# A change to a kernel

A Trainium2 kernel in raw Bass. Each change is traced through the code before it is run; then its result is given, and at the end why.

## The inputs

From the reference program:

~~~python
D_MODEL = 1024
BATCH = 1
SEQ = 512
DEPTH = 1
DEC_BATCH = 8
DEC_SEQ = 1
PAST_LEN = 512
PAGE_SIZE = 128
SSD_HEADS = 16
SSD_HEAD_DIM = 64
SSD_WIDTH = SSD_HEADS * SSD_HEAD_DIM
SSD_GROUPS = 2
SSD_STATE = 128
SSD_CONV = 4
SSD_CONV_DIM = SSD_WIDTH + 2 * SSD_GROUPS * SSD_STATE
SSD_CHUNK = 128
SC_WIDTH = 512
SC_CONV = 3
SB_HEADS = 8
SB_HEAD_DIM = 64
SB_WIDTH = SB_HEADS * SB_HEAD_DIM
SB_BLOCK = 128
SB_BIAS_INIT = -6.0
N_BRANCHES = 3
D_FF = 2816
EPS = 1e-6
IN_SPLITS = (N_BRANCHES * D_MODEL, SSD_WIDTH, SSD_CONV_DIM, SSD_HEADS,
             SC_WIDTH, SC_WIDTH, SC_WIDTH, SB_WIDTH, SB_WIDTH, SB_WIDTH)
IN_COLS = sum(IN_SPLITS)
kernel_name = "hybrid_ssd_shortconv_stickbreaking_macaron_step"
~~~

The reference program's inputs, by name, type and shape:

~~~text
x_prompt: float32 [1, 512, 1024]
x_sample: float32 [8, 1, 1024]
cache_sb_k: float32 [1, 40, 128, 8, 64]
cache_sb_v: float32 [1, 40, 128, 8, 64]
page_table: int32 [8, 4]
state_ssd: float32 [1, 8, 16, 64, 128]
state_ssd_conv: float32 [1, 8, 3, 1536]
state_sc_conv: float32 [1, 8, 2, 512]
ffn1_norm: float32 [1, 1024]
ffn1_w_gate: float32 [1, 1024, 2816]
ffn1_w_up: float32 [1, 1024, 2816]
ffn1_w_down: float32 [1, 2816, 1024]
mix_norm: float32 [1, 1024]
w_in: float32 [1, 1024, 8720]
gate_bias: float32 [1, 3072]
ssd_conv_w: float32 [1, 4, 1536]
ssd_conv_b: float32 [1, 1536]
ssd_dt_bias: float32 [1, 16]
ssd_a_log: float32 [1, 16]
ssd_d: float32 [1, 16]
ssd_norm: float32 [1, 1024]
sc_conv_w: float32 [1, 3, 512]
sb_q_norm: float32 [1, 64]
sb_k_norm: float32 [1, 64]
sb_logit_bias: float32 [1, 8]
w_proj_a: float32 [1, 1024, 1024]
w_proj_b: float32 [1, 512, 1024]
w_proj_c: float32 [1, 512, 1024]
w_out: float32 [1, 1024, 1024]
ffn2_norm: float32 [1, 1024]
ffn2_w_gate: float32 [1, 1024, 2816]
ffn2_w_up: float32 [1, 1024, 2816]
ffn2_w_down: float32 [1, 2816, 1024]
~~~

## The kernel

This version passes the check below. Parts that the changes do not touch are left out, as marked.

~~~python
from contextlib import ExitStack
import concourse.bass as bass
from concourse import mybir
F32 = mybir.dt.float32
F32R = mybir.dt.float32r
I32 = mybir.dt.int32
ALU = mybir.AluOpType
ACT = mybir.ActivationFunctionType
AX_X = mybir.AxisListType.X
ds = bass.ds
P = 128
D = 1024
NP = 512
NS = 8
T = NP + NS
HALF = T // 2
DT = D // P
# ... lines 18 to 20 left out
HD = 64
SB_HEADS = 8
SB_T = SB_HEADS * HD // P
PAGES = 4
SSD_HEADS = 16
SSD_T = SSD_HEADS * HD // P
GROUPS = 2
GT = SSD_T // GROUPS
CH = NP // P
XBC_T = SSD_T + 2 * GROUPS
SC_T = 4
# ... lines 32 to 45 left out
GATES = 3 * DT
G_PRE, G_K, G_V, G_POST = 2, NS, NS, 2
G_PREP = GATES - G_PRE - G_K - G_V - G_POST
G0_PREP = G_PRE + G_K
# ... lines 50 to 56 left out
U_GATE, O_GATE = U_ATT + 8 * SB_T, O_ATT + 8 * SB_T
# ... lines 58 to 71 left out
        self.sem, self.n = sem, n
    def now(self, i, k=0):
        return self.n * i + (self.n + k + 1)
    def before(self, i, k=0):
# ... lines 76 to 78 left out
        self.eng, self.sem, self.n, self.step = eng, sem, 0, 0
# ... lines 80 to 88 left out
def build(nc, ins, outs):
    ctx = ExitStack()
    with ctx:
        def sb(name, shape, dt=F32):
            return ctx.enter_context(nc.sbuf_tensor(name, shape, dt))
        def sem(name):
            return ctx.enter_context(nc.semaphore(name))
# ... lines 96 to 103 left out
        rstd = sb("rstd", [P, T])
# ... lines 105 to 111 left out
        after = sb("after", [P, P])
# ... lines 113 to 115 left out
        conv_w = sb("conv_w", [P, 5, XBC_T])
# ... lines 117 to 121 left out
        eps = sb("eps", [P, 1])
        one = sb("one", [P, 1])
        table = sb("table", [1, NS * PAGES], I32)
        ps = ctx.enter_context(nc.psum_tensor("ps", [P, 8, 512], F32))
        flat = ps[:, :, :].rearrange("p b c -> p (b c)")
        def plan(at, *tenants):
            made = []
            for name, shape, dt in tenants:
                size = 4
                for n in shape[1:]:
                    size *= n
                made.append(nc.alloc_sbuf_tensor_at(name, shape, dt, offset=arena_at + at))
                at += (size + 31) // 32 * 32
            assert at <= ARENA, (tenants[0][0], at, ARENA)
            return made + [at]
# ... lines 137 to 141 left out
        gates, end_gates = plan(after_x, ("gates", [P, GATE_SLOTS, T], F32))
        assert end_gates <= ARENA - 4 * T * 48
        zs, yc, yb, xb, qdec, dt_t, la_t, end_branch = plan(
            0, ("zs", [P, SSD_T, T], F32), ("yc", [P, SB_T, T], F32), ("yb", [P, SC_T, T], F32),
            ("xb", [P, XBC_T, 3 + T], F32), ("qdec", [P, SB_T, NS], F32), ("dt_t", [SSD_HEADS, T], F32),
            ("la_t", [SSD_HEADS, T], F32))
        ysq, ysum, _ = plan(4 * T * (SSD_T + SB_T + SC_T), ("ysq", [P, 2, T], F32), ("ysum", [P, GROUPS, T], F32))
        qr, kr, vr, qh, kh, v_tok, zb, lg, spl, strict, _ = plan(
# ... lines 150 to 152 left out
        pages, q_row, qb, zd, lgd, spd, end_sample = plan(
# ... lines 154 to 156 left out
        expand, _ = plan(end_sample - 4 * 3 * 256 - 4 * NS * 512, ("expand", [SSD_HEADS, SSD_T, P], F32))
        (bt, ct, dt_tok, la_tok, cs_tok, to_end, ch_dec, cs_t, sprev, scprev, cdec, ctmp, dtda, dtda_t, xdd, bc_row,
         _) = plan(
            end_sample, ("bt", [P, GROUPS, NP], F32), ("ct", [P, GROUPS, NP], F32),
            ("dt_tok", [P, CH, SSD_HEADS], F32), ("la_tok", [P, CH, SSD_HEADS], F32),
            ("cs_tok", [P, CH, SSD_HEADS], F32), ("to_end", [P, CH, SSD_HEADS], F32),
            ("ch_dec", [P, CH, SSD_HEADS], F32), ("cs_t", [SSD_HEADS, T], F32),
# ... lines 164 to 174 stand in the diff
        head_cs = la_t[:, 0:NP], dt_t[:, 0:NP]
        def x_tile(t):
            return xb[:, t, 0:NP]
        x_kept = nc.dram_tensor("x_kept", (P, DT, T), F32, kind="Internal").ap()
        bc_kept = nc.dram_tensor("bc_kept", (2 * GROUPS * NS, P), F32, kind="Internal").ap()
        q_kept = nc.dram_tensor("q_kept", (SB_T * NS, P), F32, kind="Internal").ap()
        gates_kept = nc.dram_tensor("gates_kept", (P, GATES, T), F32, kind="Internal").ap()
        row_e, row_s, row_l = sq[0:SSD_HEADS, :], sumsq[0:SSD_HEADS, :], cs_t[:, :]
        def acc(o):
            return ps[:, 2 * (o % 2):2 * (o % 2) + 2, 0:HALF]
        def halves(ap):
            return ap.rearrange("p (a b) -> p a b", a=2)
# ... lines 187 to 200 left out
        xg_ready = sem("xg_ready")
# ... lines 202 to 204 left out
        rms_ready = sem("rms_ready")
        rstd_ready = sem("rstd_ready")
        x_saved = sem("x_saved")
# ... lines 208 to 213 left out
        def signal(name, n):
            signals.append(Signal(sem(name), n))
            return signals[-1]
# ... lines 217 to 239 left out
        kq_ready = signal("kq_ready", SLOTS)
# ... lines 241 to 247 left out
        pvd_done = signal("pvd_done", SLOTS)
# ... lines 249 to 258 left out
        bc_landed = sem("bc_landed")
        prep_d = sem("prep_d")
        prep_a = sem("prep_a")
# ... lines 262 to 267 stand in the diff
        xs_turned = signal("xs_turned", 2)
        xd_ready = signal("xd_ready", 2)
        xde_ready = signal("xde_ready", 2)
        states_ready = signal("states_ready", 2)
        hin_ready = signal("hin_ready", 2)
        hfin_written = [sem("hfin_written0"), sem("hfin_written1")]
        head_cs_ready = signal("head_cs_ready", 4)
        cs_spread = signal("cs_spread", 4)
        seg_ready = signal("seg_ready", 4)
        decay_ready = signal("decay_ready", 4)
        ecs_ready = signal("ecs_ready", 4)
        csc_ready = signal("csc_ready", 4)
        g_ready = signal("g_ready", 4)
        y_summed = signal("y_summed", 2)
# ... lines 282 to 288 stand in the diff
        ysum_ready = sem("ysum_ready")
        ysum_spread = sem("ysum_spread")
        yroot_ready = sem("yroot_ready")
# ... lines 292 to 305 left out
        def load_unit(u0, step, src, kt):
            s = u0 % STAGES
            nc.sync.wait_ge(unit_split, u0 + 1 + step)
            nc.sync.dma_start(stage[:, s, 0:kt, :], src).then_inc(w_landed[s], 16)
# ... lines 310 to 346 left out
        def gates_stored(eng, count):
            for b in range(2):
                eng.wait_ge(gate_kept[b], 16 + 8 * count)
# ... lines 350 to 359 left out
        def branches_stored(eng):
            for written in state_written:
                eng.wait_ge(written, 16 * SC_T)
            eng.wait_ge(hfin_written[0], 16 * SSD_T)
# ... lines 364 to 368 left out
        def _(sp):
# ... lines 370 to 378 left out
            def ffn_loads(n, u_a, u_b):
# ... lines 380 to 385 left out
                with sp.Fori(0, 2) as i:
                    for j in range(12):
                        k0, kt = DOWN_K[j % 3]
# ... lines 389 to 396 stand in the diff
                    if j == 5:
                        sp.wait_ge(qk_normed.sem, qk_normed.now(t, 1))
                        sp.dma_start(outs["k_t"][:, ds(t, 1), :], kh[:, :].unsqueeze(1)).then_inc(kv_written, 16)
                        sp.dma_start(outs["v_t"][:, ds(t, 1), :], vr[:, :].unsqueeze(1)).then_inc(kv_written, 16)
# ... lines 401 to 427 left out
            sp.dma_start(sprev[:, :, :, :], ins["ssd_prev"]).then_inc(conv_in, 16)
            sp.dma_start(scprev[:, :, :, :], ins["sc_prev"]).then_inc(conv_in, 16)
# ... lines 430 to 442 left out
            def load_state(t):
# ... lines 444 to 447 left out
                sp.dma_start(state[:, k, :, :], state_ap(ins["state_ssd"], t)).then_inc(state_landed[k], 16)
            def load_bc(g):
                for k, dst in enumerate((bb, cbb)):
                    rows = bc_kept[(GROUPS * k + g) * NS:(GROUPS * k + g + 1) * NS, :]
                    sp.dma_start(dst[:, :, :].rearrange("p b n -> p (b n)"),
                                 rows.rearrange("b n -> (b n)").partition_broadcast(P)).then_inc(bc_landed, 16)
# ... lines 454 to 461 left out
            sp.dma_start(outs["ssd_conv_p"], xb[:, :, NP:NP + 3]).then_inc(out_written, 16)
            sp.dma_start(outs["ssd_conv_s"][:, :, 2, :], xb[:, :, 3 + NP:3 + T]).then_inc(out_written, 16)
            sp.wait_ge(conv_in, 32)
            sp.dma_start(outs["ssd_conv_s"][:, :, 0:2, :], sprev[:, :, 1:3, :]).then_inc(out_written, 16)
            sp.dma_start(outs["sc_conv_s"][:, :, 0, :], scprev[:, :, 1, :]).then_inc(out_written, 16)
            for t in range(SSD_T):
# ... lines 468 to 475 left out
                sp.dma_start(outs["ssd_p"][:, P * t:P * t + P], hin[:, CH, :]).then_inc(hfin_written[0], 16)
                sp.wait_ge(state_ready.sem, state_ready.now(0, t))
                sp.dma_start(state_ap(outs["ssd_s"], t), state[:, t % 2, :, :]).then_inc(state_written[t % 2], 16)
            wait_sctail(sp)
            sp.dma_start(outs["sc_conv_p"], sctail[:, :, 0:2]).then_inc(out_written, 16)
            sp.dma_start(outs["sc_conv_s"][:, :, 1, :], sctail[:, :, 2:2 + NS]).then_inc(out_written, 16)
# ... lines 482 to 487 left out
            sp.wait_ge(x_saved, 16)
            sp.dma_start(x[:, :, :], x_kept).then_inc(x_back, 16)
# ... lines 490 to 498 left out
        def _(act):
            link = Chain(act, act_step)
            act.sem_inc(unit_done, SPLITS)
            def square(n, k):
                if n:
                    act.wait_ge(xg_ready, n * DT + k + 1)
                else:
# ... lines 506 to 515 stand in the diff
                        m = j // 2
                        h = 2 * i + (2 * a + m)
# ... lines 518 to 524 stand in the diff
                            nc.scalar.activation(silu[:, :], silu[:, :], ACT.Silu).then_inc(silu_ready, 1)
                        else:
                            nc.scalar.activation(hid_hi[:, ds(h, 1), :], prod[:, :].unsqueeze(1), ACT.Copy
# ... lines 528 to 541 left out
            for name, tile in (("gate_b", gate_b[:, :]), ("conv_w", conv_w[:, :, :]), ("sc_w", sc_w[:, :, :]),
                               ("qk_g", qk_g[:, :]), ("ssd_cols", ssd_cols[:, :, :]), ("ssd_rows", ssd_rows[:, :]),
                               ("table", table[:, :])):
                act.dma_start(tile, ins[name]).then_inc(landed, 16)
            act.dma_start(sb_bias[:, :], ins["sb_bias"].partition_broadcast(P)).then_inc(landed, 16)
# ... lines 547 to 555 stand in the diff
                def rms_inverse(k, dst):
                    act.wait_ge(qk_summed.sem, qk_summed.now(t, k))
                    link(nc.scalar.activation(halves(dst), ps[:, 4 + 2 * k:6 + 2 * k, 0:HALF], ACT.Ln,
                                              bias=eps[:, 0:1], scale=1.0 / HD))
                    nc.scalar.activation(dst, dst, ACT.Exp, scale=-0.5).then_inc(qk_root.sem, 1)
                def softplus_log(e):
                    act.wait_ge(z_biased.sem, z_biased.now(t, e))
                    link(nc.scalar.activation(lg[:, e, :], zb[:, e, :], ACT.Abs))
                    link(nc.scalar.activation(lg[:, e, :], lg[:, e, :], ACT.Exp, scale=-1.0))
                    nc.scalar.activation(lg[:, e, :], lg[:, e, :], ACT.Ln, bias=one[:, 0:1]).then_inc(log_ready.sem, 1)
                def weights(e):
                    act.wait_ge(tail_taken.sem, tail_taken.now(t, e))
                    nc.scalar.activation(zb[:, e, :], zb[:, e, :], ACT.Exp).then_inc(w_exped.sem, 1)
# ... lines 569 to 598 left out
            link(nc.scalar.activation(lgd[:, :, :, :], lgd[:, :, :, :], ACT.Exp, scale=-1.0))
            nc.scalar.activation(lgd[:, :, :, :], lgd[:, :, :, :], ACT.Ln, bias=one[:, 0:1]).then_inc(lgd_ready, 1)
            act.wait_ge(prep_d, 1)
            link(nc.scalar.activation(row_e, dt_t[:, :], ACT.Abs))
            nc.scalar.activation(row_e, row_e, ACT.Exp, scale=-1.0).then_inc(prep_a, 1)
            nc.scalar.activation(ssd_rows[:, 1:2], ssd_rows[:, 1:2], ACT.Exp).then_inc(prep_a, 1)
            pass_gate(G0_PREP)
            act.wait_ge(prep_d, 2)
            nc.scalar.activation(row_l, row_s, ACT.Ln).then_inc(prep_a, 1)
            act.wait_ge(wd_raw, 1)
            nc.scalar.activation(zd[:, :, :, :], zd[:, :, :, :], ACT.Exp).then_inc(wd_ready, 1)
            pass_gate(G0_PREP + 1)
            act.wait_ge(prep_d, 3)
            nc.scalar.activation(dtda_t[:, 1, :], la_t[:, NP:T], ACT.Exp).then_inc(prep_a, 1)
            pass_gate(G0_PREP + 2)
            act.wait_ge(prep_d, 5)
            nc.scalar.activation(to_end[:, :, :], to_end[:, :, :], ACT.Exp).then_inc(prep_a, 1)
            nc.scalar.activation(ch_dec[:, :, :], flat[:, 7 * 512:7 * 512 + CH * SSD_HEADS].rearrange(
                "p (c h) -> p c h", c=CH), ACT.Exp).then_inc(prep_a, 1)
            pass_gate(G0_PREP + 3)
            for k in range(4):
# ... lines 620 to 626 stand in the diff
            def pick(t, e):
                h = 2 * t + e
                act.wait_ge(cs_spread.sem, cs_spread.now(0, h - 2))
                nc.scalar.activation(head_cs[e], cs_t[:, 0:NP], ACT.Copy, scale=ident[0:SSD_HEADS, h:h + 1]
                                     ).then_inc(head_cs_ready.sem, 1)
            def decays(t, e):
                act.wait_ge(seg_ready.sem, seg_ready.now(0, 2 * t + e))
                nc.scalar.activation(csc[:, e, :], ps[:, (6, 4)[e], :], ACT.Exp).then_inc(ecs_ready.sem, 1)
                nc.scalar.activation(gbuf[:, e, :], gbuf[:, e, :], ACT.Exp).then_inc(decay_ready.sem, 1)
            act.wait_ge(prep_d, 7)
            for e in range(2):
                pick(0, e)
            with act.Fori(0, NS // SLOTS) as i:
                for b in range(SLOTS):
                    pass_gate(G0_V + b, SLOTS * i)
                    act.wait_ge(conv_ready.sem, conv_ready.now(i, b))
                    nc.scalar.activation(xb[:, ds(SLOTS * i + b, 1), 0:NP], (sq, sumsq)[b % 2][:, 0:NP].unsqueeze(1),
# ... lines 644 to 650 left out
            for t in range(SSD_T):
# ... lines 652 to 656 left out
                if t < SSD_T - 1:
# ... lines 658 to 660 left out
                if t == GT:
                    act.wait_ge(out_written, 64)
                if t >= GT:
                    for n in range(2 * (t - GT), min(2 * (t - GT) + 2, SSD_T - 1)):
                        square_y(n)
            def split_y(first, src, n, tiles):
                act.wait_ge(yprod_ready, n + 1)
                nc.scalar.activation(y_hi[:, first:first + tiles, :], src, ACT.Copy).then_inc(yhi_ready, 1)
            post = (U_POST - (GATES - G_POST), O_POST - (GATES - G_POST))
            pass_gate(GATES - 2, first=post)
            square_y(SSD_T - 1)
# ... lines 672 to 682 stand in the diff
                slot = n % GATE_SLOTS
                act.wait_ge(gate_landed[slot], 16 * (n // GATE_SLOTS + 1))
                nc.scalar.activation(gates[:, slot, :], gates[:, slot, :], ACT.Sigmoid, bias=gate_b[:, column:column + 1]
                                     ).then_inc(gate_open, 1)
            for c in range(DT):
# ... lines 688 to 693 stand in the diff
            for c in range(DT):
                round_unit(U_MERGE_A + c + 1, 0, DT)
# ... lines 696 to 704 left out
        def _(dve):
# ... lines 706 to 708 left out
            nc.vector.memset(eps[:, :], EPS).then_inc(consts_set, 1)
# ... lines 710 to 714 left out
            def make_xg(c, n, count):
                nc.vector.tensor_scalar(xg_hi[:, c, :], x[:, c, :], norms[:, n, c:c + 1], None, ALU.mult
                                        ).then_inc(xg_hi_ready, 1)
                dve.wait_ge(xg_hi_ready, count + 1)
# ... lines 719 to 728 stand in the diff
                def turn(a, i):
                    for j in range(4):
                        m = j // 2
                        h = 2 * i + (2 * a + m)
# ... lines 733 to 739 stand in the diff
                        else:
                            dve.wait_ge(silu_ready, h + (1 + (n - 1) * FT))
                            link(nc.vector.tensor_tensor(silu[:, :], silu[:, :], rstd[:, :], ALU.mult))
                            wait_unit(dve, u, 4 * i)
                            nc.vector.tensor_tensor(halves(prod[:, :]), acc(o), halves(silu[:, :]), ALU.mult
                                                    ).then_inc(acc_read, 1)
                            dve.wait_ge(hid_hi_ready, h + (1 + (n - 1) * FT))
                            nc.vector.tensor_tensor(hid_lo[:, ds(h, 1), :], prod[:, :].unsqueeze(1),
# ... lines 748 to 754 left out
            def add_to_x(c, o, factor, n):
                nc.vector.scalar_tensor_tensor(halves(x[:, c, :]), acc(o), factor, halves(x[:, c, :]),
                                               ALU.mult, ALU.add).then_inc(acc_read, 1)
# ... lines 758 to 769 left out
                dve.wait_ge(x_landed[c], 16)
                make_xg(c, 0, c)
# ... lines 772 to 778 stand in the diff
            wait_unit(dve, U_DT)
            dve.wait_ge(x_saved, 16)
            nc.vector.tensor_tensor(halves(dt_t[:, :]), acc(O_DT)[0:SSD_HEADS], halves(rstd[0:SSD_HEADS, :]), ALU.mult
                                    ).then_inc(acc_read, 1)
            nc.vector.memset(xb[:, :, 0:3], 0.0)
            link(nc.vector.tensor_tensor(strict[:, :], upto[:, :], ident[:, :], ALU.subtract))
            with dve.Fori(0, SB_T) as t:
# ... lines 786 to 793 left out
                def take_x(j):
                    take(5 + j, xb[:, ds(3 * t + j, 1), 3:3 + T].rearrange("p o (a b) -> p (o a) b", a=2))
                def bias_z(e):
                    dve.wait_ge(scored.sem, scored.now(t, e))
                    nc.vector.tensor_scalar(zb[:, e, :], flat[:, 2048:2048 + SCORES],
                                            sb_bias[:, ds(2 * t + e, 1)], None, ALU.add).then_inc(z_biased.sem, 1)
# ... lines 800 to 857 left out
                nc.vector.tensor_copy(yc[:, ds(t, 1), 0:NP], ps[:, 7:8, :]).then_inc(yc_ready.sem, 1)
# ... lines 859 to 874 left out
            for g in range(G_PRE):
                pass_gate(g)
                for k in range(GROUPS):
                    conv((bt, ct)[g][:, k, :], SSD_T + GROUPS * g + k).then_inc(bc_conved, 1)
# ... lines 879 to 891 left out
            nc.vector.tensor_scalar(dt_t[:, :], dt_t[:, :], ssd_rows[:, 0:1], None, ALU.add).then_inc(prep_d, 1)
# ... lines 893 to 899 left out
            nc.vector.tensor_scalar(row_s, row_e, 1.0, None, ALU.add).then_inc(prep_d, 1)
            dve.wait_ge(prep_d, 2)
            link(nc.vector.scalar_tensor_tensor(la_t[:, :], row_s, -1.0, row_e, ALU.add, ALU.subtract))
            take_gate(U_GATE + G0_PREP, O_GATE + G0_PREP, G0_PREP)
# ... lines 904 to 908 left out
            link(nc.vector.reciprocal(row_s, row_s))
            link(nc.vector.tensor_tensor(la_t[:, :], la_t[:, :], row_s, ALU.mult))
            link(nc.vector.tensor_tensor(row_l, row_l, la_t[:, :], ALU.subtract))
            link(nc.vector.scalar_tensor_tensor(dt_t[:, :], dt_t[:, :], 0.0, row_l, ALU.max, ALU.add))
            nc.vector.tensor_copy(dtda_t[:, 0, :], dt_t[:, NP:T])
            nc.vector.tensor_scalar(la_t[:, :], dt_t[:, :], ssd_rows[:, 1:2], -1.0, ALU.mult, ALU.mult
                                    ).then_inc(prep_d, 1)
            pass_gate(G0_PREP + 1)
            dve.wait_ge(prep_p, 1)
            tok = "p (c h) -> p c h"
# ... lines 919 to 924 stand in the diff
                                    ALU.subtract).then_inc(prep_d, 1)
            pass_gate(G0_PREP + 3)
            dve.wait_ge(prep_p, 3)
# ... lines 928 to 943 stand in the diff
                link.loop(i, 3 * SLOTS)
                for b in range(SLOTS):
                    pass_gate(G0_V + b, SLOTS * i)
                    t = ds(SLOTS * i + b, 1)
                    conved = (sq, sumsq)[b % 2][:, 0:NP].unsqueeze(1)
# ... lines 949 to 952 left out
                    link(nc.vector.tensor_scalar(conved, xb[:, t, 0:NP], conv_w[:, 0, t], conv_w[:, 4, t], ALU.mult,
                                                 ALU.add))
                    for k in range(1, 4):
                        tap_ = nc.vector.scalar_tensor_tensor(conved, xb[:, t, k:k + NP], conv_w[:, k, t], conved,
                                                              ALU.mult, ALU.add)
# ... lines 958 to 962 left out
            nc.vector.memset(hin[:, 0, :], 0.0)
            nc.vector.memset(scx[:, 0:2], 0.0)
            pvd = ps[:, 7, 0:NS * SB_HEADS].rearrange("p (b t e) -> p e t b", b=NS, t=SB_T)
            for e in range(2):
                rows = slice(HD * e, HD * e + HD)
                nc.vector.tensor_copy(yc[rows, :, NP:T], pvd[rows, e]).then_inc(yc_sampled, 1)
# ... lines 969 to 978 left out
            dve.wait_ge(cb_ready, GROUPS)
# ... lines 980 to 987 left out
            def tile_states(t):
# ... lines 989 to 991 left out
                last = nc.vector.tensor_copy(hin[:, 1, :], ps[:, 5, 0:P])
                for c in range(1, CH):
                    link(last)
                    for e in range(2):
                        cols = slice(HD * e, HD * e + HD)
                        last = nc.vector.scalar_tensor_tensor(
                            hin[:, c + 1, cols], hin[:, c, cols], ch_dec[:, c, 2 * t + e:2 * t + e + 1],
                            ps[:, 5, P * c + HD * e:P * c + HD * e + HD], ALU.mult, ALU.add)
                last.then_inc(hin_ready.sem, 1)
            def head_seg(t, e):
                h = 2 * t + e
                dve.wait_ge(cs_spread.sem, cs_spread.now(0, h))
                for c in range(CH):
                    last = nc.vector.tensor_scalar(gbuf[:, e, P * c:P * c + P], ps[:, (6, 4)[e], P * c:P * c + P],
                                                   cs_tok[:, c, h:h + 1], 0.0, ALU.subtract, ALU.min)
                last.then_inc(seg_ready.sem, 1)
            def head_g(t, e):
                dve.wait_ge(decay_ready.sem, decay_ready.now(0, 2 * t + e))
                nc.vector.tensor_tensor(gbuf[:, e, :], gbuf[:, e, :], cb[:, t // GT, :], ALU.mult
                                        ).then_inc(g_ready.sem, 1)
            def tile_y(t):
                x_t = x_tile(t)
# ... lines 1014 to 1026 stand in the diff
                link(nc.vector.scalar_tensor_tensor(ydec[:, :], cdec[:, t, :], ssd_cols[:, 0, t:t + 1], ydec[:, :],
                                                    ALU.mult, ALU.add))
                nc.vector.tensor_tensor(zs[:, t, NP:T], zs[:, t, NP:T], ydec[:, :], ALU.mult
                                        ).then_inc(sample_done.sem, 1)
            def sc_unit(it, j):
                u, o = U_SSD + 3 * it + j, O_SSD + 3 * it + j
                wait_unit(dve, u)
                if j == 0:
                    scaled(halves(silu[:, :]), o).then_inc(acc_read, 1)
                    wait_output(dve, o)
                    link(nc.vector.tensor_tensor(silu[:, :], silu[:, :], rstd[:, :], ALU.mult))
                elif j == 1:
                    nc.vector.tensor_tensor(halves(scx[:, 2:2 + T]), acc(o), halves(silu[:, :]), ALU.mult
                                            ).then_inc(acc_read, 1)
                    wait_output(dve, o)
                    nc.vector.tensor_copy(sctail[:, it, :], scx[:, NP:2 + T]).then_inc(sc_tail_copied, 1)
                    link(nc.vector.tensor_scalar(prod[:, 0:NP], scx[:, 0:NP], sc_w[:, 0, it:it + 1], None, ALU.mult))
                    for n in range(1, 3):
                        link(nc.vector.scalar_tensor_tensor(prod[:, 0:NP], scx[:, n:n + NP], sc_w[:, n, it:it + 1],
                                                            prod[:, 0:NP], ALU.mult, ALU.add))
                    link(nc.vector.tensor_scalar(prod[:, NP:T], scx[:, 2 + NP:2 + T], sc_w[:, 2, it:it + 1], None,
                                                 ALU.mult))
                    for n in range(2):
                        link(nc.vector.scalar_tensor_tensor(prod[:, NP:T], scprev[:, it, n, :],
                                                            sc_w[:, n, it:it + 1], prod[:, NP:T], ALU.mult, ALU.add))
                    link(nc.vector.tensor_tensor(prod[:, :], prod[:, :], rstd[:, :], ALU.mult))
                else:
                    nc.vector.tensor_tensor(halves(yb[:, it, :]), acc(o), halves(prod[:, :]), ALU.mult
                                            ).then_inc(acc_read, 1)
            for t in range(SSD_T):
# ... lines 1057 to 1066 left out
                head_g(t, 0)
                head_g(t, 1)
                if t % 2:
# ... lines 1070 to 1076 stand in the diff
            tile_y(SSD_T - 1)
            sample_y(SSD_T - 1)
            def low_y(first, src, n, tiles):
                dve.wait_ge(yhi_ready, n + 1)
                nc.vector.tensor_tensor(y_lo[:, first:first + tiles, :], src,
                                        y_hi[:, first:first + tiles, :].bitcast(F32), ALU.subtract).then_inc(y_split, 1)
            post = (U_POST - (GATES - G_POST), O_POST - (GATES - G_POST))
            pass_gate(GATES - 2, first=post)
# ... lines 1085 to 1088 left out
            pass_gate(GATES - 1, first=post)
            gates_stored(dve, GATES)
            for c in range(DT):
                rest_unit(U_MERGE + c + 1, 0, DT)
                for n, (done, dst) in enumerate(((b_done, part[:, c, :]), (unit_done, silu[:, :]))):
                    dve.wait_ge(gate_open, 2 * c + n + 1)
                    dve.wait_ge(done, c + 1 if n == 0 else SPLITS + U_MERGE + c + 1)
                    nc.vector.tensor_tensor(halves(dst), acc(O_MERGE + n), halves(gates[:, (2 * c + n) % GATE_SLOTS, :]),
# ... lines 1097 to 1099 left out
                if c in (1, 3):
                    g = c // 2
                    dve.wait_ge(yroot_ready, g + 1)
# ... lines 1103 to 1109 left out
            for c in range(DT):
# ... lines 1111 to 1116 left out
                nc.vector.tensor_tensor(halves(total[:, :]), acc(O_MERGE_A + c),
                                        halves(gates[:, (2 * DT + c) % GATE_SLOTS, :]), ALU.mult).then_inc(acc_read, 1)
# ... lines 1119 to 1132 left out
        def _(pool):
# ... lines 1134 to 1142 left out
            def add_squares(n):
                for k in range(DT):
# ... lines 1145 to 1147 left out
                    else:
                        pool.wait_ge(sumsq_ready, n * DT + k)
                        nc.gpsimd.tensor_tensor(sumsq[:, :], sumsq[:, :], sq[:, :], ALU.add).then_inc(sumsq_ready, 1)
# ... lines 1151 to 1156 stand in the diff
                    pool.wait_ge(page_landed[b], 64 * i + 64)
                    tiles = pages[:, b, :, :].rearrange("p g (t f) -> p g t f", f=P)
                    query = qb[:, :, ds(SLOTS * i + b, 1), :].rearrange("p t o f -> p (o t) f")
                    nc.gpsimd.tensor_tensor(tiles, tiles, query.unsqueeze(1).broadcast_to([P, PAGES, SB_T, P]),
# ... lines 1161 to 1164 left out
            link(nc.gpsimd.affine_select(out=e2, in_=e2, compare_op=ALU.is_ge, fill=0.0, base=0,
                                         pattern=[[1, SSD_T * P]], channel_multiplier=-HD))
            nc.gpsimd.affine_select(out=e2, in_=e2, compare_op=ALU.is_ge, fill=0.0, base=HD - 1,
                                    pattern=[[-1, SSD_T * P]], channel_multiplier=HD).then_inc(expand_set, 1)
            pool.wait_ge(bc_row_ready, 1)
            pool.dma_start(bc_kept, bc_row[:, :]).then_inc(bc_row_kept, 16)
            def add_y(t):
                total = ysum[:, t // GT, :]
                pool.wait_ge(ysq_ready, t + 1)
                if t % GT == 0:
                    nc.gpsimd.tensor_copy(total, ysq[:, t % 2, :]).then_inc(ysum_ready, 1)
                else:
                    pool.wait_ge(ysum_ready, t)
# ... lines 1178 to 1184 stand in the diff
                nc.gpsimd.tensor_tensor(xde[:, :, :].rearrange("p c (h d) -> p c h d", h=2),
                                        xd[:, :, :].rearrange("p c (h d) -> p c h d", h=2),
                                        to_end[:, :, 2 * t:2 * t + 2].unsqueeze(3).broadcast_to([P, CH, 2, HD]),
                                        ALU.mult).then_inc(xde_ready.sem, 1)
                for e in range(2):
                    pool.wait_ge(ecs_ready.sem, ecs_ready.now(0, 2 * t + e))
                    nc.gpsimd.tensor_tensor(csc[:, e, :], csc[:, e, :], ct[:, t // GT, :], ALU.mult
                                            ).then_inc(csc_ready.sem, 1)
                k = t % 2
# ... lines 1194 to 1201 stand in the diff
                        add_y(n)
            def load_back(n):
                c = n // 2 if n < 2 * DT else n - 2 * DT
                g = (1 + n % 2) * DT + c if n < 2 * DT else c
                slot = n % GATE_SLOTS
                if n >= GATE_SLOTS:
# ... lines 1208 to 1216 stand in the diff
            add_squares(2)
        @block.tensor
        def _(pe):
            def stats(n):
                pe.wait_ge(sumsq_ready, DT * (n + 1))
                for h in range(2):
                    mm = nc.tensor.matmul(ps[:, 4 + h, 0:HALF], ones[:, :], sumsq[:, h * HALF:(h + 1) * HALF],
                                          start=True, stop=True)
                mm.then_inc(stats_ready, 1)
            def ffn(n, u_a, o_a, u_b, o_b):
                for j in range(4):
                    multiply_unit(u_a + j, 0, o_a + j, 0, DT, xg,
                                  ready=(lambda k: (xg_ready, 2 * (n - 1) * DT + k + 1)) if j == 0 else None)
# ... lines 1230 to 1308 left out
            def gate(g, step=0, first=(U_GATE, O_GATE)):
                multiply_unit(first[0] + g, step, first[1] + g, step, DT, xg)
            nc.tensor.transpose(ps[0:SB_T * NS, 4, 0:P], qdec[:, :, :].rearrange("p t b -> p (t b)"), ident[:, :]
                                ).then_inc(q_turned, 1)
            for g in range(G_PRE):
                gate(g)
            with pe.Fori(0, NS // SLOTS) as i:
# ... lines 1316 to 1321 stand in the diff
                for later in range(g, PAGES):
                    mm = nc.tensor.matmul(ps[:, 6, W8 * g:W8 * g + W8], (after if later == g else ones)[:, :],
                                          spd[:, later, :, :].rearrange("p b h -> p (b h)"), start=later == g,
# ... lines 1325 to 1331 stand in the diff
                    mm = nc.tensor.transpose(ps[:, bank, R * c:R * c + R], src[:, P * c:P * c + P], ident[0:R, 0:R])
            mm.then_inc(prep_p, 1)
            gate(G0_PREP + 2)
            pe.wait_ge(prep_d, 4)
# ... lines 1336 to 1339 left out
            gate(G0_PREP + 3)
            pe.wait_ge(prep_d, 5)
# ... lines 1342 to 1345 left out
            for t in range(SSD_T):
# ... lines 1347 to 1349 left out
            pe.wait_ge(prep_d, 7)
            pe.wait_ge(prep_a, 11)
            nc.tensor.transpose(ps[0:2 * GROUPS * NS, 4, 0:P], cdec[:, SSD_T:XBC_T, :].rearrange("p t b -> p (t b)"),
# ... lines 1353 to 1376 left out
            pe.wait_ge(b_tok_ready, GROUPS)
            pe.wait_ge(cb_ready, GROUPS)
# ... lines 1379 to 1419 left out
            pe.wait_ge(ysum_ready, SSD_T)
            for g in range(GROUPS):
# ... lines 1422 to 1424 left out
                mm.then_inc(ysum_spread, 1)
# ... lines 1426 to 1498 left out
~~~

## The check

Each version is built for the chip and then run in the instruction-level simulator with its race detector on. The run must end, and the outputs must be finite and agree with the reference within bounds. A version can fail by a data race, a semaphore race, a deadlock, NaN or inf, wrong values, a read of memory that it has not written, or a refusal by the build. The simulator fills memory that was never written with NaN and refuses most reads of bytes that still belong to an earlier tile.

## Change 1, to the kernel above

~~~diff
--- before.py
+++ after.py
@@ -164,11 +164,11 @@
             ("sprev", [P, XBC_T, 3, NS], F32), ("scprev", [P, SC_T, 2, NS], F32), ("cdec", [P, XBC_T, NS], F32),
             ("ctmp", [P, XBC_T, NS], F32), ("dtda", [P, SSD_T, 2, NS], F32), ("dtda_t", [SSD_HEADS, 2, NS], F32),
             ("xdd", [P, SSD_T, NS], F32), ("bc_row", [2 * GROUPS * NS, P], F32))
-        (b_tok, cb, xd, xde, hin, gbuf, csc, state, stmp, bb, cbb, ydec, scx, sctail, end_ssd) = plan(
+        (b_tok, cb, xd, xde, hin, gbuf, csc, state, stmp, outer, bb, cbb, ydec, scx, sctail, end_ssd) = plan(
             end_branch, ("b_tok", [P, GROUPS, CH, P], F32), ("cb", [P, GROUPS, NP], F32),
             ("xd", [P, CH, P], F32), ("xde", [P, CH, P], F32),
             ("hin", [P, CH + 1, P], F32), ("gbuf", [P, 2, NP], F32), ("csc", [P, 2, NP], F32),
-            ("state", [P, 2, NS, P], F32), ("stmp", [P, NS, P], F32), ("bb", [P, NS, P], F32),
+            ("state", [P, 2, NS, P], F32), ("stmp", [P, NS, P], F32), ("outer", [P, NS, P], F32), ("bb", [P, NS, P], F32),
             ("cbb", [P, NS, P], F32), ("ydec", [P, NS], F32), ("scx", [P, 2 + T], F32),
             ("sctail", [P, SC_T, 2 + NS], F32))
         assert end_ssd <= end_sample
@@ -262,6 +262,8 @@
         prep_p = sem("prep_p")
         conv_in = sem("conv_in")
         zs_ready = sem("zs_ready")
+        cdec_conved = sem("cdec_conved")
+        xdd_ready = sem("xdd_ready")
         ssd_written = sem("ssd_written")
         conv_ready = signal("conv_ready", SLOTS)
         xs_ready = signal("xs_ready", SLOTS)
@@ -282,7 +284,6 @@
         y_ready = signal("y_ready", 2)
         state_landed = [sem("state_landed0"), sem("state_landed1")]
         state_written = [sem("state_written0"), sem("state_written1")]
-        outer_ready = signal("outer_ready", 2)
         state_ready = signal("state_ready", 2)
         sample_done = signal("sample_done", 2)
         ysq_ready = sem("ysq_ready")
@@ -389,8 +390,6 @@
                         load_unit(u_b + j, 12 * i, wd[:, k0:k0 + kt, ds((i * 4 + j // 3) * P, P)], kt)
             ffn_loads(1, U_FFN1A, U_FFN1B)
             load_unit(U_DT, 0, w["w_in"][:, :, COL_DT:COL_DT + P], DT)
-            sp.wait_ge(xg_ready, 2 * DT)
-            sp.dma_start(x_kept, x[:, :, :]).then_inc(x_saved, 16)
             with sp.Fori(0, SB_T) as t:
                 for j in range(8):
                     load_unit(U_ATT + j, 8 * t, w["w_in"][:, :, ds(t * w_in_step[j] + w_in_att[j], P)], DT)
@@ -506,10 +505,13 @@
                     act.wait_ge(x_landed[k], 16)
                 act.wait_ge(sumsq_ready, n * DT + k)
                 nc.scalar.activation(sq[:, :], x[:, k, :], ACT.Square).then_inc(sq_ready, 1)
-            def root(n):
+            def inverse_rms(n):
+                act.preload_act_table_set("natural_log_exp_and_others")
                 act.wait_ge(stats_ready, n + 1)
-                nc.scalar.activation(halves(rstd[:, :]), ps[:, 4:6, 0:HALF], ACT.Sqrt, bias=eps[:, 0:1],
-                                     scale=1.0 / D).then_inc(rms_ready, 1)
+                nc.scalar.activation(halves(rstd[:, :]), ps[:, 4:6, 0:HALF], ACT.Ln, bias=eps[:, 0:1], scale=1.0 / D
+                                     ).then_inc(rms_ready, 1)
+                act.wait_ge(rms_ready, n + 1)
+                nc.scalar.activation(rstd[:, :], rstd[:, :], ACT.Exp, scale=-0.5).then_inc(rstd_ready, 1)
             def ffn_a(n, u_a, o_a):
                 def turn(a, i):
                     for j in range(4):
@@ -518,7 +520,7 @@
                         u, o = u_a + 4 * a + j, o_a + 4 * a + j
                         round_unit(u + 1, 4 * i, DT)
                         if a == 0 and j == 0:
-                            root(2 * (n - 1))
+                            inverse_rms(2 * (n - 1))
                             act.preload_act_table(ACT.Silu)
                         wait_output(act, o, 4 * i)
                         if j % 2 == 0:
@@ -547,9 +549,8 @@
             ffn_a(1, U_FFN1A, O_FFN1A)
             ffn_b(1, U_FFN1B)
             round_unit(U_ATT, 0, DT)
-            root(1)
+            inverse_rms(1)
             act.wait_ge(landed, 8 * 16)
-            act.preload_act_table_set("natural_log_exp_and_others")
             with act.Fori(0, SB_T) as t:
                 link.loop(t, 2 + 2 * 2)
                 up = 8 * t
@@ -620,7 +621,7 @@
                 part = (bt, ct)[k // 2][:, k % 2, :]
                 act.wait_ge(bc_conved, k + 1)
                 nc.scalar.activation(part, part, ACT.Silu).then_inc(prep_a, 1)
-            act.wait_ge(prep_d, 8)
+            act.wait_ge(cdec_conved, 1)
             nc.scalar.activation(cdec[:, :, :], cdec[:, :, :], ACT.Silu).then_inc(prep_a, 1)
             nc.scalar.activation(zs[:, :, :], zs[:, :, :], ACT.Silu).then_inc(zs_ready, 1)
             assert G_PREP == 4
@@ -672,11 +673,6 @@
             split_y(8, yb[:, :, :], 0, 4)
             split_y(12, yc[:, :, :], 1, 4)
             pass_gate(GATES - 1, first=post)
-            for g in range(GROUPS):
-                act.wait_ge(ysum_spread, g + 1)
-                link(nc.scalar.activation(halves(ysum[:, g, :]), ps[:, 4 + 2 * g:6 + 2 * g, 0:HALF], ACT.Ln,
-                                          bias=eps[:, 0:1], scale=1.0 / (GT * P)))
-                nc.scalar.activation(ysum[:, g, :], ysum[:, g, :], ACT.Exp, scale=-0.5).then_inc(yroot_ready, 1)
             def open_gate(n):
                 c = n // 2 if n < 2 * DT else n - 2 * DT
                 column = (1 + n % 2) * DT + c if n < 2 * DT else c
@@ -688,6 +684,13 @@
                 round_unit(U_MERGE + c + 1, 0, DT)
                 open_gate(2 * c)
                 open_gate(2 * c + 1)
+                if c == 0:
+                    act.preload_act_table_set("natural_log_exp_and_others")
+                    for g in range(GROUPS):
+                        act.wait_ge(ysum_spread, g + 1)
+                        link(nc.scalar.activation(halves(ysum[:, g, :]), ps[:, 4 + 2 * g:6 + 2 * g, 0:HALF], ACT.Ln,
+                                                  bias=eps[:, 0:1], scale=1.0 / (GT * P)))
+                        nc.scalar.activation(ysum[:, g, :], ysum[:, g, :], ACT.Exp, scale=-0.5).then_inc(yroot_ready, 1)
                 if c in (2, 4):
                     g = c // 2 - 1
                     split_y(GT * g, zs[:, GT * g:GT * g + GT, :], 2 + g, GT)
@@ -719,10 +722,6 @@
                 nc.vector.scalar_tensor_tensor(xg_lo[:, c, :], x[:, c, :], norms[:, n, c:c + 1],
                                                xg_hi[:, c, :].bitcast(F32), ALU.mult, ALU.subtract
                                                ).then_inc(xg_ready, 1)
-            def invert_rms(n):
-                dve.wait_ge(rms_ready, n + 1)
-                nc.vector.reciprocal(rstd[:, :], rstd[:, :]).then_inc(rstd_ready, 1)
-                dve.wait_ge(rstd_ready, n + 1)
             def scaled(dst, o):
                 return nc.vector.tensor_tensor(dst, acc(o), halves(rstd[:, :]), ALU.mult)
             def ffn_a(n, u_a, o_a):
@@ -733,7 +732,7 @@
                         u, o = u_a + 4 * a + j, o_a + 4 * a + j
                         rest_unit(u + 1, 4 * i, DT)
                         if a == 0 and j == 0:
-                            invert_rms(2 * (n - 1))
+                            dve.wait_ge(rstd_ready, 2 * n - 1)
                         if j % 2 == 0:
                             wait_unit(dve, u, 4 * i)
                             scaled(halves(silu[:, :]), o).then_inc(acc_read, 1)
@@ -772,7 +771,7 @@
             ffn_a(1, U_FFN1A, O_FFN1A)
             ffn_b(1, U_FFN1B, O_FFN1B)
             rest_unit(U_ATT, 0, DT)
-            invert_rms(1)
+            dve.wait_ge(rstd_ready, 2)
             dve.wait_ge(landed, 8 * 16)
             dve.wait_ge(consts_set, CONSTS)
             link(nc.vector.tensor_scalar(qk_g[:, 0:1], qk_g[:, 0:1], HD ** -0.5, None, ALU.mult))
@@ -919,6 +918,14 @@
             nc.vector.tensor_copy(dt_tok[:, :, :], ps[:, 4, 0:CH * R].rearrange(tok, c=CH))
             nc.vector.tensor_copy(la_tok[:, :, :], ps[:, 5, 0:CH * R].rearrange(tok, c=CH)).then_inc(prep_d, 1)
             pass_gate(G0_PREP + 2)
+            dve.wait_ge(conv_in, 32)
+            def tap(k):
+                return conv_w[:, k, :].unsqueeze(2).broadcast_to([P, XBC_T, NS])
+            link(nc.vector.tensor_tensor(cdec[:, :, :], sprev[:, :, 0, :], tap(0), ALU.mult))
+            for src, k in ((sprev[:, :, 1, :], 1), (sprev[:, :, 2, :], 2), (xb[:, :, 3 + NP:3 + T], 3)):
+                link(nc.vector.tensor_tensor(ctmp[:, :, :], src, tap(k), ALU.mult))
+                link(nc.vector.tensor_tensor(cdec[:, :, :], cdec[:, :, :], ctmp[:, :, :], ALU.add))
+            nc.vector.tensor_tensor(cdec[:, :, :], cdec[:, :, :], tap(4), ALU.add).then_inc(cdec_conved, 1)
             dve.wait_ge(prep_p, 2)
             link(nc.vector.tensor_copy(cs_tok[:, :, :], ps[:, 6, 0:CH * R].rearrange(tok, c=CH)))
             nc.vector.tensor_tensor(to_end[:, :, :], ps[:, 7, 0:CH * R].rearrange(tok, c=CH), cs_tok[:, :, :],
@@ -928,16 +935,8 @@
             nc.vector.tensor_copy(cs_t[:, 0:NP], ps[0:R, 4, :]).then_inc(prep_d, 1)
             nc.vector.tensor_copy(dtda[:, :, :, :], ps[:, 5, 0:SSD_T * 2 * NS].rearrange(
                 "p (t k b) -> p t k b", t=SSD_T, k=2)).then_inc(prep_d, 1)
-            dve.wait_ge(conv_in, 32)
-            def tap(k):
-                return conv_w[:, k, :].unsqueeze(2).broadcast_to([P, XBC_T, NS])
-            link(nc.vector.tensor_tensor(cdec[:, :, :], sprev[:, :, 0, :], tap(0), ALU.mult))
-            for src, k in ((sprev[:, :, 1, :], 1), (sprev[:, :, 2, :], 2), (xb[:, :, 3 + NP:3 + T], 3)):
-                link(nc.vector.tensor_tensor(ctmp[:, :, :], src, tap(k), ALU.mult))
-                link(nc.vector.tensor_tensor(cdec[:, :, :], cdec[:, :, :], ctmp[:, :, :], ALU.add))
-            nc.vector.tensor_tensor(cdec[:, :, :], cdec[:, :, :], tap(4), ALU.add).then_inc(prep_d, 1)
             dve.wait_ge(prep_a, 11)
-            link(nc.vector.tensor_tensor(xdd[:, :, :], cdec[:, 0:SSD_T, :], dtda[:, :, 0, :], ALU.mult))
+            nc.vector.tensor_tensor(xdd[:, :, :], cdec[:, 0:SSD_T, :], dtda[:, :, 0, :], ALU.mult).then_inc(xdd_ready, 1)
             dve.wait_ge(bc_turned, 1)
             nc.vector.tensor_copy(bc_row[:, :], ps[0:2 * GROUPS * NS, 4, 0:P]).then_inc(bc_row_ready, 1)
             with dve.Fori(0, NS // SLOTS) as i:
@@ -1014,13 +1013,9 @@
                 dve.wait_ge(y_summed.sem, y_summed.now(0, t))
                 link(nc.vector.scalar_tensor_tensor(x_t, x_t, ssd_cols[:, 0, t:t + 1], ps[:, 7, :], ALU.mult, ALU.add))
                 nc.vector.tensor_tensor(zs[:, t, 0:NP], zs[:, t, 0:NP], x_t, ALU.mult).then_inc(y_ready.sem, 1)
-            def sample_outer(t):
+            def sample_y(t):
                 if t % GT == 0:
                     dve.wait_ge(bc_landed, 32 * (t // GT + 1))
-                nc.vector.tensor_tensor(stmp[:, :, :], bb[:, :, :],
-                                        xdd[:, t, :].unsqueeze(2).broadcast_to([P, NS, P]), ALU.mult
-                                        ).then_inc(outer_ready.sem, 1)
-            def sample_y(t):
                 dve.wait_ge(state_ready.sem, state_ready.now(0, t))
                 link(nc.vector.tensor_tensor(stmp[:, :, :], state[:, t % 2, :, :], cbb[:, :, :], ALU.mult))
                 link(nc.vector.tensor_reduce(ydec[:, :], stmp[:, :, :], AX_X, ALU.add))
@@ -1070,7 +1065,6 @@
                     rest_unit(u + 2, 0, DT)
                 if t:
                     sample_y(t - 1)
-                sample_outer(t)
                 sc_unit(it, t % 2)
                 rest_unit(u + (1, 3)[t % 2], 0, DT)
             sc_unit(SC_T - 1, 2)
@@ -1151,6 +1145,8 @@
             add_squares(0)
             pool.wait_ge(stats_ready, 1)
             add_squares(1)
+            pool.wait_ge(xg_ready, 2 * DT)
+            pool.dma_start(x_kept, x[:, :, :]).then_inc(x_saved, 16)
             pool.wait_ge(qb_landed, 16)
             with pool.Fori(0, NS // SLOTS) as i:
                 for b in range(SLOTS):
@@ -1178,7 +1174,8 @@
                     nc.gpsimd.tensor_tensor(total, total, ysq[:, t % 2, :], ALU.add).then_inc(ysum_ready, 1)
             pool.wait_ge(pvd_done.sem, pvd_done.now(NS // SLOTS - 1, SLOTS - 1))
             pool.wait_ge(prep_a, 11)
-            pool.wait_ge(prep_d, 8)
+            pool.wait_ge(prep_d, 7)
+            pool.wait_ge(xdd_ready, 1)
             for t in range(SSD_T):
                 pool.wait_ge(xd_ready.sem, xd_ready.now(0, t))
                 pool.wait_ge(states_ready.sem, states_ready.now(0, t - 1))
@@ -1194,8 +1191,11 @@
                 pool.wait_ge(state_landed[k], 16 * (t // 2 + 1))
                 link(nc.gpsimd.tensor_tensor(state[:, k, :, :], state[:, k, :, :],
                                              dtda[:, t, 1, :].unsqueeze(2).broadcast_to([P, NS, P]), ALU.mult))
-                pool.wait_ge(outer_ready.sem, outer_ready.now(0, t))
-                nc.gpsimd.tensor_tensor(state[:, k, :, :], state[:, k, :, :], stmp[:, :, :], ALU.add
+                if t % GT == 0:
+                    pool.wait_ge(bc_landed, 32 * (t // GT + 1))
+                link(nc.gpsimd.tensor_tensor(outer[:, :, :], bb[:, :, :],
+                                             xdd[:, t, :].unsqueeze(2).broadcast_to([P, NS, P]), ALU.mult))
+                nc.gpsimd.tensor_tensor(state[:, k, :, :], state[:, k, :, :], outer[:, :, :], ALU.add
                                         ).then_inc(state_ready.sem, 1)
                 if t >= GT:
                     for n in range(2 * (t - GT), 2 * (t - GT) + 2):
@@ -1208,9 +1208,10 @@
                     wait_output(pool, O_MERGE + n - GATE_SLOTS)
                 pool.dma_start(gates[:, slot, :], gates_kept[:, g, :]).then_inc(gate_landed[slot], 16)
             pool.wait_ge(y_split, 2)
-            gates_stored(pool, GATES)
+            gates_stored(pool, GATES - G_POST)
             for n in range(GATE_SLOTS):
                 load_back(n)
+            gates_stored(pool, GATES)
             for n in range(GATE_SLOTS, GATES):
                 load_back(n)
             pool.wait_ge(y_split, 4)
@@ -1316,6 +1317,7 @@
                 for b in range(SLOTS):
                     gate(G_PRE + b, SLOTS * i)
             gate(G0_PREP)
+            gate(G0_PREP + 1)
             pe.wait_ge(spd_ready, 1)
             W8 = NS * SB_HEADS
             for g in range(PAGES):
@@ -1325,7 +1327,6 @@
                                           stop=later == PAGES - 1)
             mm.then_inc(taild_ready, 1)
             R = SSD_HEADS
-            gate(G0_PREP + 1)
             pe.wait_ge(prep_d, 3)
             for c in range(CH):
                 for bank, src in ((4, dt_t), (5, la_t)):
~~~

### Trace

1. The diff, in order.
   - `outer` [P, NS, P] joins the SSD arena plan, so `bb`, `cbb`, `ydec`, `scx` and `sctail` move up 4096 bytes.
   - Semaphores `cdec_conved` and `xdd_ready` appear; signal `outer_ready` goes.
   - The `x_kept` store moves from SP to Pool.
   - `root` plus DVE `invert_rms` become ACT `inverse_rms` (Ln, Exp); DVE waits `rstd_ready` instead.
   - The cdec convolution moves ahead of `prep_p` 2, and `prep_d` now ends at 7.
   - The ysum root on ACT moves behind the first two `open_gate` calls.
   - `sample_outer` moves from DVE to Pool.
   - `gates_stored` on Pool splits into 22 and 24.
   - PE issues `gate(G0_PREP + 1)` before the tail matmuls.

2. Space and overlays. `end_branch` is 16640+8320+8320+25120+128+2080+2080 = 62688. The SSD plan up to `stmp` takes 35328 bytes; with `outer`, `bb`, `cbb`, `ydec`, `scx`, `sctail` it takes 49920, so `end_ssd` is 112608. `end_sample` depends on left-out lines, so the assert total cannot be formed. May `outer` overwrite live sampling data? Its first write follows `xdd_ready`, which follows the DVE copy of `dtda` out of PSUM. The `expand` consumers and the Pool query loop lie before that point: Pool itself ran the products with `qb` earlier in its queue. `scx` and `sctail` are written after the DVE loop over V. Nothing visible remains live there.

3. `inverse_rms`. Calls are n = 0, 1, 2. Ln reads banks 4 and 5 and increments `rms_ready` to 1, 2, 3; ACT waits `n + 1` before Exp reads `rstd`, so the same-engine read after write is fenced. Exp increments `rstd_ready` to 1, 2, 3. DVE waits `2 * n - 1` = 1 and 3 in the two FFNs and 2 in between. exp(-0.5 ln(v/D + eps)) is the inverse root. Can Ln overwrite `rstd` while DVE still uses the old value? `stats_ready` 2 needs squares of x after FFN1, which DVE updated after its uses. Both functions sit in `natural_log_exp_and_others` per the Trainium skill page on ScalarE activation LUTs, so the removed later preload is covered by `inverse_rms(1)`.

4. `x_kept`. Pool waits `xg_ready` 2*DT = 16, the same fence SP had, then stores and adds 16 to `x_saved`. Could the arena over x be rewritten first? DVE still has `dve.wait_ge(x_saved, 16)` before writing `dt_t`, and the zs tiles, which lie at x's offset, follow it. SP reloads x behind the same semaphore. Pool's earlier waits (`stats_ready` 1, the squares) do not depend on `x_saved`. No cycle.

5. `prep_d` renumbering. Increments are dt bias 1, `row_s` 2, `la_t` 3, token copies 4, `to_end` 5, `cs_t` 6, `dtda` 7. Waits seen: ACT 1, 2, 3, 5, 7; DVE 2; PE 3, 4, 5, 7; Pool 7. None expects 8. ACT waits `cdec_conved` 1 before Silu on `cdec`, which is the eleventh `prep_a`: 1 Abs/Exp, 2 rows, 3 Ln, 4 dtda_t, 5 and 6 the two Exps, 7 to 10 the parts. PE's transpose of `cdec` and DVE's `xdd` wait 11. ACT's next Silu takes `zs`, and no `zs` write lies among the printed lines between the old and new convolution places. `pick` still has `prep_d` 7 before it reads `cs_t`.

6. Early convolution. It needs `sprev` (`conv_in` 32), `conv_w` and xb columns 515 to 522. The V loop's in-place writes touch only columns 0 to NP and come later. Each step is linked, the final one signals `cdec_conved`. SP issues the two loads after left-out lines; the wait moves by one gate only, and no printed line makes SP depend on the work now behind it.

7. `xdd`. It lost its link, but its only reader is Pool, which waits `xdd_ready` 1. DVE's next instruction copies PSUM into `bc_row`, which is unrelated.

8. Pool outer product, t=0: state multiply is linked, wait `bc_landed` 32, `outer` = bb*xdd linked, then the add signals `state_ready`. All operands are SBUF, legal for GpSimd. t=3 needs no new wait. At t=4 the wait is 64, both DMAs of the second group. May `load_bc(1)` overwrite `bb` under Pool's t=3 read? Its wait is left out, but it must protect `cbb` until DVE's `sample_y(3)`, and that runs after `state_ready` 3, hence after Pool's `outer` read. The old graph also made state 4 depend on the second load, so no new cycle. DVE's `stmp` is now private; DVE still waits 32 and then 64 for `cbb`. `outer` at t+1 follows t's add on Pool, each core handling its own partitions, with a linked state multiply between.

9. Split `gates_stored`. Count 22 asks 16+176 = 192 of each semaphore, that is eleven stores on top of the opening 16. The first loads, with slots n = 0..7 if there are eight, fetch g = 8, 16, 9, 17, 10, 18, 11, 19, all below 22. Is 192 reachable by a mixture of store 20 and store 22 on one semaphore? The Trainium skill's DMA page warns of two DMAs in flight sharing one. The opening credit of 16 is the shape of a two-slot staging buffer, whose reuse requires the earlier store to finish; the issuing lines are left out. Even a shortfall of store 20 or 21 would not touch g up to 19. The targets lie over `yc`, released by `y_split` 2.

10. ysum root. ACT at c=0 opens gates 0 and 1, which need only Pool's loads, then waits `ysum_spread` 1 and 2. DVE at c=0 needs `gate_open` 1 and 2, already given; at c=1 it waits `yroot_ready` 1. Merge accumulators are banks 0 to 3, so banks 4 to 7 keep the spread sums. No loop of waits.

11. PE order. `gate(G0_PREP + 1)` needs its weight split by ACT and DVE. ACT rounds it in `pass_gate(G0_PREP)`, before `wd_raw`. Does DVE finish its half before waiting for `taild_ready`? In the merge loop the rest of the next unit precedes the taking of the present one, and the same order here would put it before `take_gate(... G0_PREP)`; the exact lines (893 to 899 and 904 to 908) are left out. `spd` does not come from this gate. This stays the one open cycle, unsupported by a printed line.

12. Weighing. The riskiest new access is Pool's read of `bb` against its reload, closed by `state_ready` ahead of `sample_y`; the riskiest order is PE's early gate, with residual doubt over hidden lines. Every printed count agrees, so the version is expected to pass.

Verdict before the run: it passes the check (chance of passing: 80 in 100).

### Result

The version failed with a data race.

~~~text
RaceCondition: Single-core race (core 0)
READ(dtda_96) without proper synchronization with prior op WRITE(dtda_96) which is DVE instruction #435, but this READ is only synchronized with DVE instructions through #433.
Prior Instruction I-3327 : DVE TensorCopy out=[dt.float32@dtda_96_set:[[128, 128], [1, 128]]] in=[dt.float32@ps_set+2560:[[4096, 128], [1, 128]]]  update:S[prep_d]++1
Current Instruction I-3329 : DVE TensorTensor wait:S[prep_a]>=11 out=[dt.float32@xdd_98_set:[[64, 128], [1, 64]]] in=[dt.float32@cdec_94_set:[[96, 128], [1, 64]], dt.float32@dtda_96_set:[[128, 128], [16, 8], [1, 8]]] op=AluOpType.mult  update:S[xdd_ready]++1
~~~

## Trying a fix

The message says that DVE's `xdd` multiply reads `dtda_96`, written by DVE instruction #435, while its waits prove DVE only through #433. Instruction #435 is the PSUM copy into `dtda`, which raises `prep_d` to 7. Before the change, the linked convolution stood between copy and multiply, and waiting for a link also proved the earlier copy. The move of those lines ahead of `dve.wait_ge(prep_p, 2)` set the fault off. What remains is `dve.wait_ge(prep_a, 11)`, raised by ACT, whose eleventh increment rests on `cdec_conved`, given before the copy. A repair must order the copy's completion before the read. `prep_d` 7 already marks it, so a DVE wait there keeps the early convolution. The other printed reader, Pool, already waits 7, and `bc_row` reads neither `dtda` nor `xdd`.

~~~diff
--- before.py
+++ after.py
@@ -937,4 +937,5 @@
                 "p (t k b) -> p t k b", t=SSD_T, k=2)).then_inc(prep_d, 1)
             dve.wait_ge(prep_a, 11)
+            dve.wait_ge(prep_d, 7)
             nc.vector.tensor_tensor(xdd[:, :, :], cdec[:, 0:SSD_T, :], dtda[:, :, 0, :], ALU.mult).then_inc(xdd_ready, 1)
             dve.wait_ge(bc_turned, 1)
~~~

The seventh `prep_d` increment belongs to the `dtda` copy itself, and all seven come from DVE in order, so the wait proves the write. It stands after that copy in the same queue, so it adds no cycle and changes no count or space. The remaining risk is a later fault that this race hid: the reload of `bb` under Pool's read, the moved tiles after `outer`, or the wait for 22 gate stores, all resting partly on left-out lines. Chance of passing: 83 in 100.

The patched version passed the check.

The run confirms that DVE's wait for `prep_d` 7 closes the race, and it brought no second fault to light; the patched version was not run on a chip. The patch cures the fault: the wait is met by the completion of the `dtda` copy itself. It keeps the early convolution and every other part of the change.

## Why change 1 failed

The rule is that program order on VectorE does not make a read see what the preceding instruction wrote; a completion wait or an explicit drain has to cover the write. It comes from the message and from the Trainium skill's VectorE page, which states that the DRAIN after every DVE op does not make a same-engine read after write safe and that stale reads of a just-written tail were measured. A chip could therefore read stale `dtda`; the failing version was not run on one. Before the change there was a second protection besides the links: ACT's `act.wait_ge(prep_d, 8)` ahead of the Silu made `prep_a` 11 imply the copy's completion. That second protection can be read from printed lines; the body of `Chain` is left out, so the protection by the links is inferred from how `link` is used.

The trace in hindsight. Step 7 went wrong. It said `xdd` "lost its link, but its only reader is Pool" and looked only at the result and the following instruction, not at the operand `dtda[:, :, 0, :]` and its writer. Step 5 counted that copy as `prep_d` 7 and listed the waits for 7 on ACT, PE and Pool, but did not ask whether DVE needed one. It also let `prep_a` 11 stand as sufficient for `xdd`, though it had just recorded that the Silu now follows `cdec_conved`. Comparing `act.wait_ge(prep_d, 8)` with its replacement shows the dropped dependency.

Step 11's doubt about PE order was not what failed, and the patched version keeps that order. Step 12 took agreeing counts as proof of order, but a count can agree while the engine that reads never waits for it.

To carry over. When a block is moved from between a write and a read on one engine, or a semaphore wait is renumbered or replaced, trace each operand of the read back to its writer and find the wait that covers that writer's completion, including those that came through another engine.
